# A change to a kernel

A Trainium2 kernel in raw Bass. Each change is traced through the code before it is run; then its result is given, and at the end why.

## The inputs

From the reference program:

~~~python
D_MODEL = 1024
BATCH = 1
SEQ = 128
DEPTH = 1
DEC_BATCH = 1
DEC_SEQ = 512
PAST_LEN = 128
GRID_W = 64
HG_HEADS = 4
HG_DK = 128
HG_DV = 128
HG_CHUNK = 64
DA_HEADS = 4
DA_DQK = 64
DA_DV = 2 * DA_DQK
Q_BLOCK = 128
N_EXPERTS = 16
EC_CAPACITY = 2
D_FF_EXPERT = 1024
ROPE_BASE = 10000.0
EPS = 1e-6
HG_W = HG_HEADS * HG_DK
HG_WV = HG_HEADS * HG_DV
DA_WQK = DA_HEADS * 2 * DA_DQK
DA_WV = DA_HEADS * DA_DV
SPLIT_SIZES = (HG_W, HG_W, HG_W, HG_WV, HG_WV, DA_WQK, DA_WQK, DA_WV, 2 * D_MODEL)
N_IN = sum(SPLIT_SIZES)
kernel_name = 'hybrid_hgrn2_diffattn_ec_moe_diffusion_step'
_drawn_inputs = setup_inputs
def setup_inputs(seed: int = 0) -> dict:
    key = jax.random.key(seed)
    ks = jax.random.split(key, 26)
    def nrm(k, shape, s):
        return jax.random.normal(k, shape, jnp.float32) * s
    D = D_MODEL
    return {
        'x_prompt': nrm(ks[0], (BATCH, SEQ, D), 1.0),
        'x_sample': nrm(ks[1], (DEC_BATCH, DEC_SEQ, D), 1.0),
        'cache_k': nrm(ks[2], (DEC_BATCH, DEPTH, PAST_LEN, DA_HEADS, 2, DA_DQK), 1.0),
        'cache_v': nrm(ks[3], (DEC_BATCH, DEPTH, PAST_LEN, DA_HEADS, DA_DV), 1.0),
        'state_hgrn': nrm(ks[4], (DEC_BATCH, DEPTH, 2, HG_HEADS, HG_DK, HG_DV), 0.5),
        'c': nrm(ks[5], (DEC_BATCH, D), 1.0),
        'c_ctx': nrm(ks[6], (D,), 1.0),
        'norm1_w': 1.0 + nrm(ks[7], (DEPTH, D), 0.02),
        'norm2_w': 1.0 + nrm(ks[8], (DEPTH, D), 0.02),
        'w_mod': nrm(ks[9], (DEPTH, D, 6 * D), 0.5 * D ** -0.5),
        'b_mod': nrm(ks[10], (DEPTH, 6 * D), 0.02),
        'w_in': nrm(ks[11], (DEPTH, D, N_IN), D ** -0.5),
        'b_gate': nrm(ks[12], (DEPTH, 2 * D), 0.02),
        'hgrn_lb_logits': nrm(ks[13], (2, DEPTH + 1, HG_W), 0.1),
        'hgrn_norm_w': 1.0 + nrm(ks[14], (DEPTH, HG_HEADS, HG_DV), 0.02),
        'qk_norm_w': 1.0 + nrm(ks[15], (DEPTH, 2, DA_DQK), 0.02),
        'diff_lambda': nrm(ks[16], (DEPTH, 4, DA_DQK), 0.1),
        'diff_subln_w': 1.0 + nrm(ks[17], (DEPTH, DA_DV), 0.02),
        'w_branch_hgrn': nrm(ks[18], (DEPTH, HG_WV, D), HG_WV ** -0.5),
        'w_branch_attn': nrm(ks[19], (DEPTH, DA_WV, D), DA_WV ** -0.5),
        'w_out': nrm(ks[20], (DEPTH, D, D), D ** -0.5),
        'router_w': nrm(ks[21], (DEPTH, D, N_EXPERTS), D ** -0.5),
        'w_exp_gate': nrm(ks[22], (DEPTH, N_EXPERTS, D, D_FF_EXPERT), D ** -0.5),
        'w_exp_up': nrm(ks[23], (DEPTH, N_EXPERTS, D, D_FF_EXPERT), D ** -0.5),
        'w_exp_down': nrm(ks[24], (DEPTH, N_EXPERTS, D_FF_EXPERT, D), D_FF_EXPERT ** -0.5),
    }
def setup_inputs(seed=0):
    import zlib
    import numpy as np
    out = dict(_drawn_inputs(seed))
    spreads = {}
    factors = {'cache_k': 3.467,
     'cache_v': 2.863,
     'state_hgrn': 8.0,
     'norm1_w': 3.01,
     'norm2_w': 8.0,
     'b_gate': 8.0,
     'hgrn_norm_w': 8.0,
     'qk_norm_w': 2.776,
     'diff_lambda': 7.664,
     'diff_subln_w': 25.076}
    for name, (base, spread) in spreads.items():
        noise = np.random.default_rng([zlib.crc32(name.encode()), seed]).standard_normal(out[name].shape)
        drawn = base * np.exp(spread * noise) if base else spread * noise
        out[name] = jnp.asarray(drawn.astype(out[name].dtype))
    for name, factor in factors.items():
        out[name] = (out[name] * factor).astype(out[name].dtype)
    return out
~~~

## The kernel

This version passes the check below. Parts that the changes do not touch are left out, as marked.

~~~python
from contextlib import ExitStack
import concourse.bass as bass
from concourse import mybir
# ... lines 4 to 9 stand in the diff
AX_X = mybir.AxisListType.X
P = 128
D = 1024
KD = D // P
NCTX, NLAT, NPAST = 128, 512, 128
T = NCTX + NLAT
NT = T // P
H = 4
# ... lines 18 to 21 left out
EPS = 1e-6
SCALE = DQK ** -0.5
LAM_INIT = 0.2
# ... lines 25 to 37 stand in the diff
        def sem(name):
            return ctx.enter_context(nc.semaphore(name))
        N_ARENA = 30680
        arena = ctx.enter_context(nc.sbuf_tensor("arena", [P, N_ARENA], F32))[:, :]
        top = [0]
        def take(n):
            a = arena[:, top[0]:top[0] + n]
            top[0] += n
            assert top[0] <= N_ARENA, (top[0], N_ARENA)
            return a
        NRAW = 3
# ... lines 49 to 55 left out
        oh = sg_flat.rearrange("p (h t) -> p h t", h=H)
        oa = take(2560).rearrange("p (h t) -> p h t", h=H)
        mg = arena[:, o_vso + 2560:o_vso + 7680].rearrange("p (c t) -> p c t", c=8)
        const = take(K_N)
        o_st = top[0] - 512
# ... lines 61 to 67 stand in the diff
        sel = const[:, K_SEL:K_SEL + 384].rearrange("p (w n) -> p w n", w=3)
        at = [0]
        def col(n):
# ... lines 71 to 75 left out
        bgate = col(16)
# ... lines 77 to 81 left out
        subln8 = take(1)
# ... lines 83 to 94 left out
        mx = take(2)
        nm, zz = [take(2) for _ in range(2)], [take(2) for _ in range(2)]
        rz = [take(2) for _ in range(3)]
        mix = take(1)
        sso, rso = take(1), take(1)
# ... lines 100 to 105 stand in the diff
        xt = [part(0, 1024), part(1024, 1024)]
        sq1 = part(2048, 1024)
        hf = part(3072, 1024).rearrange("p (k t) -> p k t", k=KD)
        qT = part(0, 2560).rearrange("p (h t) -> p h t", h=H)
        kT = part(2560, 2560).rearrange("p (h t) -> p h t", h=H)
# ... lines 111 to 115 left out
        onb = part(11776, 128)
# ... lines 117 to 131 left out
        SC = part(9600, 768).rearrange("p (d j e) -> p d j e", d=2, j=3)
# ... lines 133 to 135 left out
        gate = part(0, 10240).rearrange("p (c t) -> p c t", c=16)
# ... lines 137 to 171 left out
        Wh = [ctx.enter_context(nc.sbuf_tensor(f"w_hi{s}", [P, 2048], F32R))[:, :] for s in range(NHL)]
        Wl = [ctx.enter_context(nc.sbuf_tensor(f"w_lo{s}", [P, 2048], F32R))[:, :] for s in range(NHL)]
        act_hi = ctx.enter_context(nc.sbuf_tensor("act_hi", [P, KD, T], F32R))[:, :, :]
        act_lo = ctx.enter_context(nc.sbuf_tensor("act_lo", [P, KD, T], F32R))[:, :, :]
# ... lines 176 to 181 left out
        def pair(n):
            return PS[:, 1024 * n:1024 * n + 1024]
        def bank(b):
            return PS[:, 512 * b:512 * b + 512]
        xpsum = pair(3).rearrange("p (k t) -> p k t", k=KD)[:, :, 0:CAP]
        def as2(a):
            return a.rearrange("p (b t) -> p b t", b=2)[:, :, 0:320]
        def halves(a):
            return a.rearrange("p (b t) -> p b t", b=2)
        full = [sem(f"psum_full{n}") for n in range(4)]
        free = [sem(f"psum_free{n}") for n in range(4)]
        ledger = [0] * 4
        USE = {}
        def use(key, pr, units=2, beside=0):
            assert key not in USE
            USE[key] = (pr, ledger[pr] - beside, ledger[pr] + units, units)
            ledger[pr] += units
        PIECES, RAWNO, SPLITNO, RELEASE = [], {}, {}, {}
        def piece(key, srcs, split=True):
            RAWNO[key] = len(PIECES)
            if split:
                SPLITNO[key] = len(SPLITNO)
            PIECES.append((key, srcs, split))
        def rows(w, c0, n, k0, k):
            return w[k0 * P:(k0 + k) * P, c0:c0 + n].rearrange("(k p) n -> p k n", p=P)
        def mod_pieces(j):
            for s in range(2):
                piece(("mod", j, s), [(0, 512, 4, rows(w_mod, 512 * j, 512, 4 * s, 4))], split=False)
        ITER = [(h, i) for h in range(H) for i in range(NT)]
        NI = len(ITER)
        STEPS = []
        for j in range(4):
            mod_pieces(j)
            STEPS.append(("mod", j))
# ... lines 216 to 261 stand in the diff
                if h + 1 < H and lv in (3, 5):
                    STEPS.append(("f", h + 1, lv // 2 - 1))
                if h + 1 < H and lv in (4, 6):
# ... lines 265 to 294 stand in the diff
        for j in LATE[2:]:
            mod_pieces(j)
            STEPS.append(("mod", j))
        STEPS.append(("top",))
        def modpair(j):
            return 3 if 6 <= j < 10 else 2
        for st in STEPS:
# ... lines 302 to 337 left out
            elif k in ("o", "oT"):
                use(st, 3)
            elif k == "states":
                h = st[1]
                use(("kT", h, 0), 3)
                use(("kT", h, 1), 3)
# ... lines 344 to 350 stand in the diff
                use(("my", c), 2 * (c % 2) + 1)
            elif k == "h2T":
                if st[1] < NT:
                    use(("h2T", st[1]), 3 if st[1] % 2 == 0 else 1)
# ... lines 355 to 359 left out
        def filled(eng, key):
            eng.wait_ge(full[USE[key][0]], USE[key][2])
        def release(ins, key):
            return ins.then_inc(free[USE[key][0]], USE[key][3])
        def begin(pe, key):
            if USE[key][1]:
                pe.wait_ge(free[USE[key][0]], USE[key][1])
        def wrote(ins, key):
            return ins.then_inc(full[USE[key][0]], USE[key][3])
        s_small = sem("s_small")
        s_late = sem("s_late")
        s_raw = [sem(f"s_raw{s}") for s in range(NRAW)]
        s_hi, s_lo = sem("s_hi"), sem("s_lo")
        s_wused = sem("s_wused")
        s_rused = sem("s_rused")
        s_x = [sem("s_xin0"), sem("s_xin1")]
        s_sq1, s_r1, s_xn, s_hf, s_hh, s_hl = (sem(n) for n in ("s_sq1", "s_r1", "s_xn", "s_hf", "s_hh", "s_hl"))
        s_cond, s_mrow, s_lbe, s_lame = sem("s_cond"), sem("s_mrow"), sem("s_lbe"), sem("s_lame")
        s_neg = sem("s_neg")
        s_pool = sem("s_pool")
        s_v = sem("s_v")
        s_sqq, s_rdq, s_rq, s_qr = sem("s_sqq"), sem("s_rdq"), sem("s_rq"), sem("s_qr")
        s_nm, s_p, s_A, s_AT = sem("s_nm"), sem("s_p"), sem("s_A"), sem("s_AT")
        s_sqo, s_ro = sem("s_sqo"), sem("s_ro")
        s_pv, s_onb, s_oaT, s_oa = sem("s_pv"), sem("s_onb"), sem("s_oaT"), sem("s_oa")
        s_sig, s_f, s_ln, s_sub, s_e, s_qk, s_attn = (sem(n) for n in ("s_sig", "s_f", "s_ln", "s_sub", "s_e", "s_qk", "s_attn"))
        s_qsilu, s_ksum = sem("s_qsilu"), sem("s_ksum")
        s_eb, s_ebl, s_ksb, s_qb, s_S, s_so = (sem(n) for n in ("s_eb", "s_ebl", "s_ksb", "s_qb", "s_S", "s_so"))
        s_sq5, s_rd5, s_r5, s_og, s_tl = sem("s_sq5"), sem("s_rd5"), sem("s_r5"), sem("s_og"), sem("s_tl")
        s_oth, s_otl, s_mgh, s_mgl, s_mg = (sem(n) for n in ("s_oth", "s_otl", "s_mgh", "s_mgl", "s_mg"))
        s_x1in, s_x1, s_sq2, s_r2, s_xn2, s_h2, s_rm, s_re, s_aff = (
            sem(n) for n in ("s_x1in", "s_x1", "s_sq2", "s_r2", "s_xn2", "s_h2", "s_rm", "s_re", "s_aff"))
        s_xrow = [sem("s_xrow0"), sem("s_xrow1")]
        s_gi, s_gt, s_kc = sem("s_gi"), sem("s_gt"), sem("s_kc")
# ... lines 394 to 399 stand in the diff
        s_icp, s_gath, s_xgT, s_xgf, s_xgh, s_xgl = (sem(n) for n in ("s_icp", "s_gath", "s_xgT", "s_xgf", "s_xgh", "s_xgl"))
        s_gt_e, s_up, s_dn, s_silu, s_a, s_aT, s_afc, s_ahi, s_alo, s_y, s_scat, s_gcp = (sem(n) for n in (
            "s_gt_e", "s_up", "s_dn", "s_silu", "s_a", "s_aT", "s_afc", "s_ahi", "s_alo", "s_y", "s_scat", "s_gcp"))
        rawfill = {}
        count = [0] * NRAW
        for n, (key, srcs, split) in enumerate(PIECES):
# ... lines 406 to 408 left out
        for key, srcs, split in PIECES:
            if not split:
                modno[key] = len(modno) + 1
        used, nw, nr = {}, 0, 0
        for key, _, _ in PIECES:
# ... lines 414 to 420 left out
            elif k in ("tok", "out"):
                if key[2] == 0:
                    nw += 1
                    used[key] = (s_wused, nw)
                else:
                    used[key] = (full[2], USE[(k, key[1], 4)][2])
            elif k == "f":
                used[key] = (full[1], USE[("f", key[1], 1)][2])
# ... lines 429 to 435 stand in the diff
        def landed(eng, key):
            eng.wait_ge(s_raw[RAWNO[key] % NRAW], rawfill[key])
        def rawv(key):
            return raw[RAWNO[key] % NRAW]
        def hl(key):
# ... lines 441 to 472 stand in the diff
        @block.sync
        def _(sp):
            small = [
                (const, A["const"]),
                (cols, A["cols"]),
# ... lines 478 to 481 left out
            for dst, src in small[0:2]:
                sp.dma_start(dst, src).then_inc(s_small, 16)
            def load(n):
                key, srcs, split = PIECES[n]
                if n >= NRAW:
                    old = PIECES[n - NRAW][0]
                    if old in SPLITNO:
                        sp.wait_ge(s_lo, SPLITNO[old] + 1)
                    else:
                        sp.wait_ge(*used[old])
                for off, cols, k, src in srcs:
                    dst = raw[n % NRAW][:, off:off + cols * k].rearrange("p (k n) -> p k n", k=k)
                    sp.dma_start(dst, src).then_inc(s_raw[n % NRAW], 16)
# ... lines 495 to 498 left out
            def load_brow(j):
                sp.dma_start((brow11 if j == 11 else brow)[0:1, :], A["b_mod"][0:1, 512 * j:512 * j + 512]).then_inc(s_brow11 if j == 11 else s_brow, 16)
# ... lines 501 to 505 left out
            for dst, src in small[2:]:
                sp.dma_start(dst, src).then_inc(s_late, 16)
# ... lines 508 to 512 left out
            for n in range(8, len(PIECES) - 1):
                if n == out_at["nk"]:
                    sp.wait_ge(s_qr, 2 * NT)
                    sp.dma_start(new_k[0, 0].rearrange("t h m d -> t (h m d)"), kctx).then_inc(s_nk, 16)
                    for d in range(2):
                        sp.dma_start(state0[:, d], A["state_hgrn"][0, 0, d].rearrange("h k e -> k h e")).then_inc(s_st0, 16)
# ... lines 519 to 528 stand in the diff
                        sp.dma_start(x1[:, i, :], x_tile[i]).then_inc(s_x1in, 16)
                    sp.dma_start(router, A["router_w"][0].rearrange("(k p) e -> p k e", p=P)).then_inc(s_x1in, 16)
            filled(sp, ("g1", 5, 1))
            load_brow(10)
            load_brow(11)
# ... lines 534 to 541 left out
            def epiece(w, e, k, slot):
                src = w[bass.ds(e, 1), bass.ts(k, 2 * P), :].rearrange("a (k p) n -> p (a k) n", p=P)
                sp.dma_start(eraw[slot].rearrange("p (k n) -> p k n", k=2), src).then_inc(s_er[slot], 16)
# ... lines 545 to 547 left out
            for n in range(8):
                if n == NRE - NRAW:
                    sp.wait_ge(s_lo, len(SPLITS))
                    sp.wait_ge(*used[("mod", LATE[-1], 1)])
# ... lines 552 to 574 left out
        def _(pool):
# ... lines 576 to 637 left out
        def _(act):
# ... lines 639 to 649 left out
            def hi(key):
                n, w = SPLITNO[key], width(key)
                landed(act, key)
                if n >= NHL:
                    act.wait_ge(*used[SPLITS[n - NHL]])
                a.activation(hl(key)[0][:, 0:w], rawv(key)[:, 0:w], ACT.Copy).then_inc(s_hi, 1)
            def evac(dst, key, func=ACT.Copy, src=None, **kw):
                filled(act, key)
                release(a.activation(dst, src, func, **kw), key)
            def da_exp(n):
                h, i = ITER[n]
                nk = 640 if i else 128
                act.wait_ge(s_nm, n + 1)
                for m in range(2):
                    filled(act, ("s", n, m))
# ... lines 665 to 674 stand in the diff
                        for c in range(2):
                            evac(G1[:, c, 512 * (j - 4):512 * (j - 3)], ("g1", j, c), src=bank(4))
                    if j in (10, 11):
                        act.wait_ge(s_mgl, 8)
                        evac(G2s[0:CAP, 512 * (j - 10):512 * (j - 9)], ("g2", j), src=bank(4)[0:CAP, :])
                elif k == "xT":
                    i = st[1]
                    act.wait_ge(s_hf, i + 1)
                    a.activation(act_hi[:, :, P * i:P * i + P], hf, ACT.Copy).then_inc(s_hh, 1)
                    if i + 2 < NT:
                        square_x(i + 2)
                elif k == "tok" and st[2] == 1:
                    g = st[1]
                    for i in range(NT):
                        key = ("tok", g, i)
                        if g < 2:
# ... lines 691 to 693 left out
                            a.activation(sqq, bank(i), ACT.Square).then_inc(s_sqq, 1)
# ... lines 695 to 702 left out
                elif k == "qkT":
                    act.wait_ge(s_hl, NT)
# ... lines 705 to 707 left out
                elif k == "da":
# ... lines 709 to 717 left out
                    if 0 <= n - 1 < NI:
# ... lines 719 to 721 left out
                        a.activation(sqo, bank(6)[:, 0:P], ACT.Square, scale=rz[(n - 1) % 3][:, 0:1], accum_out=sso).then_inc(s_sqo, 1)
                    if 0 <= n < NI:
                        nk = 640 if ITER[n][1] else 128
                        if n:
                            act.wait_ge(s_pv, n)
# ... lines 727 to 734 stand in the diff
                        act.wait_ge(s_scan, h)
                        filled(act, ("diag", h - 1))
                    evac(halves(Fb[:, d, :]), st, ACT.Sigmoid, src=as2(pair(d)))
# ... lines 738 to 744 left out
                elif k == "lev":
                    h, lv = st[1], st[2]
                    act.wait_ge(s_sub, LEVELS * h + lv + 1)
                    a.activation(E[lv % 2], E[lv % 2], ACT.Exp).then_inc(s_e, 1)
                elif k == "prep":
                    h = st[1]
                    act.wait_ge(s_qk, LEVELS * (h + 1))
# ... lines 752 to 760 left out
                elif k == "sq":
                    h = st[1]
                    filled(act, ("o", h))
                    a.activation(sq5, pair(3)[:, 0:T], ACT.Square).then_inc(s_sq5, 1)
# ... lines 765 to 781 stand in the diff
                        act.wait_ge(s_mg, 8)
                        for c in range(8):
                            a.activation(act_hi[:, c, :], mg[:, c, :], ACT.Copy).then_inc(s_mgh, 1)
# ... lines 785 to 795 left out
            def xhi(e):
                act.wait_ge(s_xgf, e + 1)
                a.activation(xh, xgt3, ACT.Copy).then_inc(s_xgh, 1)
            def ahi(e):
                act.wait_ge(s_aT, e + 1)
                a.activation(ah, xpsum, ACT.Copy).then_inc(s_ahi, 1)
# ... lines 802 to 814 left out
            def ehi_at(e, j):
                act.wait_ge(s_er[(j + 2) % NRE], (e * 2 + (j - 4) // 6 + 1) * 16)
                act.wait_ge(s_eu, e * 12 + (j - 6))
                a.activation(Wh[(j + 2) % NHL], eraw[(j + 2) % NRE], ACT.Copy).then_inc(s_eh, 1)
# ... lines 819 to 838 left out
        def _(dve):
# ... lines 840 to 851 left out
            def lo(key):
                n, w = SPLITNO[key], width(key)
                dve.wait_ge(s_hi, n + 1)
                h_, l_ = hl(key)
                v.tensor_tensor(l_[:, 0:w], rawv(key)[:, 0:w], h_[:, 0:w].bitcast(F32), ALU.subtract).then_inc(s_lo, 1)
# ... lines 857 to 870 left out
            def norm_q(g, i):
# ... lines 872 to 878 left out
                release(v.tensor_tensor(q3, bank(i).rearrange("p (g e) -> p g e", g=8), r, ALU.mult), ("tok", g, i))
                read(("tok", g, i))
                dve.wait_ge(free[i // 2], USE[("tok", g, i)][2])
# ... lines 882 to 902 left out
            def da_comb(n):
                nk = 640 if ITER[n][1] else 128
                dve.wait_ge(free[1], USE[("s", n, 1)][2])
                dve.wait_ge(free[0], USE[("s", n, 0)][2])
# ... lines 907 to 910 left out
                v.scalar_tensor_tensor(out=p0, in0=p1, scalar=mix, in1=p0, op0=ALU.mult, op1=ALU.add).then_inc(s_A, 1)
                own(s_A)
# ... lines 913 to 919 stand in the diff
                return a.rearrange("p (g b) -> p g b", b=128 >> lv)
            def part_of(a, lv, second):
                half = 64 >> lv
                b = blocks(a, lv)
                return b[:, :, half:2 * half] if second else b[:, :, 0:half]
            def sub(h, lv):
                half = 64 >> lv
# ... lines 927 to 934 left out
                v.tensor_tensor(part_of(e[:, 1, :], lv, 1), rb, b[:, :, half:2 * half], ALU.subtract).then_inc(s_sub, 1)
                own(s_sub)
            def place(h, lv):
                nb, half = 1 << lv, 64 >> lv
                for d in range(2):
                    filled(dve, ("lev", h, lv, d))
                    out = attn.rearrange("p (c g b) -> p c g b", c=NT, g=nb)
# ... lines 942 to 948 stand in the diff
            link(v.tensor_tensor(lbt[:, :, 0, :], lbl[:, :, 0, :], lbs, ALU.subtract))
            v.tensor_tensor(lbt[:, :, 1, :], lbl[:, :, 1, :], lbs, ALU.subtract).then_inc(s_lbt, 1)
# ... lines 951 to 954 left out
            v4 = lamv.rearrange("p (a b) e -> p a b e", b=2)
            link(v.tensor_tensor(lamp, v4[:, :, 0, :], v4[:, :, 1, :], ALU.mult))
# ... lines 957 to 966 stand in the diff
                    release(v.tensor_tensor(modc[:, 4 * j:4 * j + 4, :], src, bcol[:, 4 * j:4 * j + 4].unsqueeze(2).broadcast_to([P, 4, 2]),
                                            ALU.add), ("modcol", j))
                    read(("modcol", j))
                    if j in (3, 9):
                        dve.wait_ge(free[modpair(j)], USE[("modcol", j)][2])
                        a_, n_, q0 = (A1, n1c, 8) if j == 3 else (A2, n2c, 32)
                        link(v.scalar_tensor_tensor(out=a_, in0=modc[:, q0:q0 + 8, :], scalar=1.0,
                                                    in1=n_.unsqueeze(2).broadcast_to([P, 8, 2]), op0=ALU.add, op1=ALU.mult))
                elif k == "xT":
# ... lines 976 to 978 left out
                    if i:
                        dve.wait_ge(s_hh, i)
                        dve.wait_ge(s_hl, i)
# ... lines 982 to 984 left out
                    dve.wait_ge(free[3], USE[("xT", i)][2])
# ... lines 986 to 990 left out
                    v.tensor_tensor(act_lo[:, :, P * i:P * i + P], hf, act_hi[:, :, P * i:P * i + P].bitcast(F32),
                                    ALU.subtract).then_inc(s_hl, 1)
# ... lines 993 to 1000 left out
                elif k == "da":
                    n_ = st[1]
                    if n_ == -1:
                        v.tensor_scalar(subln8, subln, 1.0 - LAM_INIT, None, ALU.mult).then_inc(s_tbl, 1)
# ... lines 1005 to 1049 left out
                elif k == "lev":
# ... lines 1051 to 1058 left out
                    half = 64 >> lv
# ... lines 1060 to 1090 left out
                elif k == "states":
# ... lines 1092 to 1094 left out
                    for d in range(2):
                        filled(dve, ("U", h, d))
                        U = bank(4 + d).rearrange("p (s e) -> p s e", s=4)
                        v.tensor_copy(SO[:, d, :], U[:, 0, :]).then_inc(s_so, 1)
                        own(s_so)
                        for j in range(3):
                            c = 1 + j if d == 0 else 4 - j
                            at = P * c + (P - 1 if d == 0 else 0)
                            old = state0[:, d, h, :] if j == 0 else SC[:, d, j - 1, :]
# ... lines 1104 to 1109 left out
                elif k == "sq":
# ... lines 1111 to 1119 left out
                    dve.wait_ge(free[3], USE[("o", h)][2])
                    v.tensor_tensor(g3, g3, sg[:, h], ALU.mult).then_inc(s_og, 1)
                    own(s_og)
                elif k == "mrg":
                    c = st[1]
                    if c == 0:
                        for q in range(8):
                            dve.wait_ge(s_oth, q + 1)
                            v.tensor_tensor(act_lo[:, q, :], (oh, oa)[q // 4][:, q % 4, :], act_hi[:, q, :].bitcast(F32),
                                            ALU.subtract).then_inc(s_otl, 1)
                            own(s_otl)
# ... lines 1131 to 1136 stand in the diff
                    filled(dve, ("my", c))
                    release(v.tensor_tensor(halves(mt[1]), as2(pair(USE[("my", c)][0])), halves(gate[:, 8 + c, :]), ALU.mult), ("my", c))
                    read(("my", c))
                    for b in ("mx", "my"):
                        dve.wait_ge(free[USE[(b, c)][0]], USE[(b, c)][2])
# ... lines 1142 to 1149 left out
                elif k == "out" and st[2] == 1:
                    nh = st[1]
                    if nh == 0:
                        dve.wait_ge(s_x1in, 16 * (NT + 1))
                        dve.wait_ge(free[2], USE[("g1", 5, 1)][2])
                    for i in range(NT):
# ... lines 1156 to 1159 left out
                        dve.wait_ge(free[i // 2], USE[("out", nh, i)][2])
# ... lines 1161 to 1163 left out
                elif k == "h2T":
# ... lines 1165 to 1169 left out
                    if i < NT:
# ... lines 1171 to 1174 left out
                        h2_, pr = h2[i % 2], USE[("h2T", i)][0]
# ... lines 1176 to 1275 left out
        def _(pe):
            t = nc.tensor
            def mm3(out, s, m, start, stop):
                (sh, sl), (mh, ml) = s, m
                t.matmul(out, sh, mh, start=start, stop=False)
                t.matmul(out, sh, ml, start=False, stop=False)
                return t.matmul(out, sl, mh, start=False, stop=stop)
# ... lines 1283 to 1285 left out
            def rows_group(kind, g, s):
                key = (kind, g, s)
                pe.wait_ge(s_lo, SPLITNO[key] + 1)
                wh, wl = both(key, 4)
                for i in range(NT):
                    if s == 0:
                        begin(pe, (kind, g, i))
                    for kk in range(4):
# ... lines 1294 to 1296 left out
                        tok = slice(P * i, P * i + P)
# ... lines 1298 to 1302 left out
            def columns(pr, wh, wl, a0, nk):
                for b in range(2):
                    ins = column_half(pr, b, wh, wl, a0, nk)
                return ins
            def column_half(pr, b, wh, wl, a0, nk):
                tok = slice(320 * b, 320 * b + 320)
# ... lines 1309 to 1325 left out
            for n, st in enumerate(STEPS):
                k = st[0]
                if k == "mod":
# ... lines 1329 to 1346 left out
                    else:
# ... lines 1348 to 1351 left out
                        for w_ in ((0, 1) if j < 6 else (2,)):
# ... lines 1353 to 1355 left out
                            bias = brow11 if j == 11 else brow
# ... lines 1357 to 1364 left out
                elif k == "split":
                    pe.wait_ge(s_hl, NT)
# ... lines 1367 to 1376 left out
                elif k == "da":
                    n_ = st[1]
                    if n_ == -1:
                        pe.wait_ge(free[3], USE[("qkT", 1, NT - 1)][2])
# ... lines 1381 to 1383 left out
                    if 0 <= n_ - 1 < NI:
                        h, i = ITER[n_ - 1]
                        nt = NT if i else 1
                        if n_ >= 2:
                            pe.wait_ge(s_onb, n_ - 1)
                        pe.wait_ge(free[2], USE[("AT", n_ - 1)][2])
                        for j in range(nt):
                            hs = slice(P * h, P * h + P)
# ... lines 1392 to 1409 stand in the diff
                    wh, wl = (w[:, 1024 * d:1024 * d + 1024].rearrange("p (k n) -> p k n", k=8) for w in hl(("f", h)))
                    if b == 0:
                        begin(pe, ("f", h, d))
                    ins = column_half(d, b, wh, wl, 0, 8)
                    if b == 1:
                        wrote(ins, ("f", h, d))
                elif k == "pq":
                    _, h, b = st
                    pe.wait_ge(s_lo, SPLITNO[("q", h)] + 1)
                    wh, wl = both(("q", h), 8)
# ... lines 1420 to 1424 left out
                elif k == "diag":
# ... lines 1426 to 1428 left out
                    for c in range(NT):
                        tok = slice(P * c, P * c + P)
                        ins = t.matmul(pair(1)[:, tok], Fb[:, 0, tok], qh[:, tok], start=True, stop=True)
                    wrote(ins, st)
                elif k == "lev":
                    h, lv = st[1], st[2]
                    pe.wait_ge(s_qk, LEVELS * h + lv + 1)
# ... lines 1436 to 1442 left out
                elif k == "states":
# ... lines 1444 to 1451 left out
                    for d in range(2):
                        begin(pe, ("U", h, d))
                        pe.wait_ge(free[3], USE[("kT", h, d)][2])
# ... lines 1455 to 1457 left out
                elif k == "o":
# ... lines 1459 to 1462 left out
                    pe.wait_ge(free[2], USE[("U", h, 1)][2])
                    for c in range(NT):
                        tok = slice(P * c, P * c + P)
# ... lines 1466 to 1472 left out
                elif k == "oT":
                    h = st[1]
                    pe.wait_ge(s_og, h + 1)
                    begin(pe, ("oT", h))
                    for c in range(NT):
# ... lines 1478 to 1489 stand in the diff
                        if c == 0:
                            pe.wait_ge(s_otl, 4 * b + 4)
                        key = ("br", b, c // 4)
                        pe.wait_ge(s_lo, SPLITNO[key] + 1)
                        wh, wl = (w[:, :, P * (c % 4):P * (c % 4) + P] for w in both(key, 4))
# ... lines 1495 to 1531 left out
            def piece_mm(pr, ready, sl, hi_, lo_, j):
                pe.wait_ge(s_el, ready)
                wh, wl = (w[sl].rearrange("p (k n) -> p k n", k=2) for w in (Wh, Wl))
# ... lines 1535 to 1585 left out
def tables():
# ... lines 1587 to 1591 left out
    for lv in range(LEVELS):
        half = 64 >> lv
        for j in range(64):
            same = s // (2 * half) == j // half
# ... lines 1596 to 1602 stand in the diff
    ang = np.stack([(tok // 64).astype(np.float32)[:, None] * f, (tok % 64).astype(np.float32)[:, None] * f], 1)
    co, si = np.cos(ang), np.sin(ang)
    co = np.stack([co, co], 2).reshape(4, P, 64)
    si = np.stack([-si, si], 2).reshape(4, P, 64)
# ... lines 1607 to 1622 left out
def kernel(**inputs):
# ... lines 1624 to 1628 left out
    arrays, A = {}, {}
    for name in _INS:
        a = _np.ascontiguousarray(inputs[name])
        arrays[f"in_{name}_dram"] = a
        A[name] = nc.dram_tensor(f"in_{name}_dram", a.shape, _mybir.dt.from_np(a.dtype), kind="ExternalInput").ap()
# ... lines 1634 to 1636 left out
    for name, a in laid.items():
        arrays[name + "_dram"] = a
        A[name] = nc.dram_tensor(name + "_dram", a.shape, F32, kind="ExternalInput").ap()
    outs = []
    for i, (shape, dtype) in enumerate(_OUTS):
        dt = _mybir.dt.from_np(_np.dtype(dtype))
        outs.append(nc.dram_tensor(f"out_{i}_dram", shape, dt, kind="ExternalOutput").ap())
# ... lines 1644 to 1646 left out
~~~

## The check

Each version is built for the chip and then run in the instruction-level simulator with its race detector on. The run must end, and the outputs must be finite and agree with the reference within bounds. A version can fail by a data race, a semaphore race, a deadlock, NaN or inf, wrong values, a read of memory that it has not written, or a refusal by the build. The simulator fills memory that was never written with NaN and refuses most reads of bytes that still belong to an earlier tile.

## Change 1, to the kernel above

~~~diff
--- before.py
+++ after.py
@@ -4,6 +4,7 @@
 F32 = mybir.dt.float32
 F32R = mybir.dt.float32r
 U32 = mybir.dt.uint32
+U8 = mybir.dt.uint8
 I32 = mybir.dt.int32
 ALU = mybir.AluOpType
 ACT = mybir.ActivationFunctionType
@@ -25,13 +26,14 @@
 LEVELS = 7
 C_HQ, C_FF, C_FB, C_HI, C_HG, C_DQ, C_DK, C_DV, C_GL = (512 * i for i in range(9))
 TOK = [C_DQ, C_DK, C_DV, C_HI, C_HG]
-K_ID, K_MASK, K_RESET, K_SEL, K_COS, K_SIN = 0, 128, 128 + 14 * 64, 1664, 2048, 2304
+K_ID, K_MASK, K_RESET, K_SEL, K_COS, K_SIN = 0, 128, 352, 992, 1376, 1632
 K_N = K_SIN + 256
 K_COLS = 245
 def fused_step(nc, A, outs):
     y_prompt, y_sample, new_k, new_v, new_state = outs
     xn_rows = nc.dram_tensor("xn_rows", (T, D), F32, kind="Internal").ap()
     y_rows = nc.dram_tensor("y_rows", (T, D), F32, kind="Internal").ap()
+    gl_raw = nc.dram_tensor("gl_raw", (16, P, T), F32, kind="Internal").ap()
     w_in, w_mod = A["w_in"][0], A["w_mod"][0]
     x_tile = [A["x_prompt"][0]] + [A["x_sample"][0, i * P:(i + 1) * P, :] for i in range(4)]
     with ExitStack() as ctx:
@@ -61,7 +63,7 @@
         take(512)
         cols = take(K_COLS)
         ident = const[:, K_ID:K_ID + 128]
-        masks = const[:, K_MASK:K_MASK + 14 * 64].rearrange("p (d l j) -> p d l j", d=2, l=LEVELS)
+        masks = const[:, K_MASK:K_MASK + 224].bitcast(U8).rearrange("p (d l j) -> p d l j", d=2, l=LEVELS)
         reset = const[:, K_RESET:K_RESET + T]
         cosT = const[:, K_COS:K_COS + 256].rearrange("p (i e) -> p i e", i=4)
         sinT = const[:, K_SIN:K_SIN + 256].rearrange("p (i e) -> p i e", i=4)
@@ -100,6 +102,7 @@
         ss5, rs5 = take(5), take(5)
         rmx, rzz, rrz = take(5), take(5), take(5)
         mrow = take(512)
+        gst = [take(320) for _ in range(2)]
         state0 = arena[:, o_st:o_st + 1024].rearrange("p (d h e) -> p d h e", d=2, h=H)
         def part(base, n):
             return X[:, base:base + n]
@@ -216,46 +219,83 @@
         for i in range(NT):
             STEPS.append(("xT", i))
         STEPS.append(("split",))
+        def gl_piece(c):
+            piece(("gl", c), [(0, 256, 8, rows(w_in, C_GL + 256 * c, 256, 0, 8))])
+        def head_pieces(h):
+            piece(("f", h), [(0, 128, 8, rows(w_in, C_FF + 128 * h, 128, 0, 8)), (1024, 128, 8, rows(w_in, C_FB + 128 * h, 128, 0, 8))])
+            piece(("q", h), [(0, 128, 8, rows(w_in, C_HQ + 128 * h, 128, 0, 8))])
+        def br_piece(b, n):
+            w = A[("w_branch_hgrn", "w_branch_attn")[b]][0]
+            piece(("br", b, n), [(0, 512, 4, rows(w, 512 * n, 512, 0, 4))])
+        def out_piece(n, s):
+            piece(("out", n, s), [(0, 512, 4, rows(A["w_out"][0], 512 * n, 512, 4 * s, 4))])
+        def split(*key):
+            STEPS.append(("sp", key))
         for g in range(5):
             for s in range(2):
                 piece(("tok", g, s), [(0, 512, 4, rows(w_in, TOK[g], 512, 4 * s, 4))])
-                STEPS.append(("tok", g, s))
-                if s == 0 and g in (1, 2):
-                    STEPS.append(("qkT", g - 1))
+        for c in range(5):
+            gl_piece(c)
+        head_pieces(0)
+        head_pieces(1)
+        gl_piece(5)
+        head_pieces(2)
+        mod_pieces(6)
+        gl_piece(6)
+        head_pieces(3)
+        mod_pieces(7)
+        gl_piece(7)
+        br_piece(0, 0)
+        br_piece(1, 0)
+        mod_pieces(8)
+        br_piece(0, 1)
+        mod_pieces(9)
+        mod_pieces(4)
+        br_piece(1, 1)
+        mod_pieces(5)
+        for n in range(2):
+            for s in range(2):
+                out_piece(n, s)
+        order = [k for k, _, sp in PIECES if sp]
+        for key in order[0:2]:
+            split(*key)
+        for n in range(10):
+            g, s = n // 2, n % 2
+            split(*order[n + 2])
+            STEPS.append(("tok", g, s))
+            if s == 0 and g in (1, 2):
+                STEPS.append(("qkT", g - 1))
+        def half(k, pr):
+            STEPS.append(("gl", k // 2, k % 2, pr))
+        def drain(k):
+            STEPS.append(("glv", k // 2, k % 2))
+        at_da = {2: ("gl", 2), 6: ("gl", 3), 10: ("gl", 4), 14: ("f", 0), 18: ("q", 0)}
         STEPS.append(("da", -1))
         for n in range(NI + 2):
             STEPS.append(("da", n))
-        def head_pieces(h):
-            piece(("f", h), [(0, 128, 8, rows(w_in, C_FF + 128 * h, 128, 0, 8)), (1024, 128, 8, rows(w_in, C_FB + 128 * h, 128, 0, 8))])
-            piece(("q", h), [(0, 128, 8, rows(w_in, C_HQ + 128 * h, 128, 0, 8))])
-        def gl_piece(c):
-            piece(("gl", c), [(0, 256, 8, rows(w_in, C_GL + 256 * c, 256, 0, 8))])
-        head_pieces(0)
-        head_pieces(1)
-        mod_pieces(6)
-        head_pieces(2)
-        mod_pieces(7)
-        head_pieces(3)
-        mod_pieces(8)
-        gl_piece(0)
-        gl_piece(1)
-        mod_pieces(9)
-        gl_piece(2)
-        gl_piece(3)
-        mod_pieces(4)
-        gl_piece(4)
-        gl_piece(5)
-        mod_pieces(5)
-        gl_piece(6)
-        gl_piece(7)
+            if 1 <= n - 1 <= 20:
+                drain(n - 2)
+            if n in at_da:
+                split(*at_da[n])
+            if 1 <= n <= 20:
+                half(n - 1, 3)
         def projections(h):
             return [("pf", h, 0, 0), ("pf", h, 0, 1), ("pf", h, 1, 0), ("pf", h, 1, 1), ("pq", h, 0), ("pq", h, 1)]
-        STEPS += projections(0)[0:2] + [("f", 0, 0)] + projections(0)[2:4] + [("f", 0, 1)] + projections(0)[4:6]
+        split("f", 1)
+        STEPS += projections(0)[0:2] + [("f", 0, 0)] + projections(0)[2:4] + [("f", 0, 1)]
+        split("q", 1)
+        STEPS += projections(0)[4:6]
         STEPS += [("fa", 0, 0), ("fa", 0, 1), ("q", 0)]
+        split("gl", 5)
         STEPS += [("pre", 0), ("diag", 0)]
+        LEVEL_SPLITS = {(0, 4): ("f", 2), (0, 6): ("q", 2), (1, 0): ("gl", 6), (1, 4): ("f", 3), (1, 6): ("q", 3), (2, 0): ("gl", 7),
+                        (2, 4): ("br", 0, 0), (2, 6): ("br", 1, 0), (3, 0): ("br", 0, 1)}
         for h in range(H):
             todo = projections(h + 1) if h + 1 < H else []
+            k0 = 20 + 4 * h
             for lv in range(LEVELS):
+                if (h, lv) in LEVEL_SPLITS:
+                    split(*LEVEL_SPLITS[h, lv])
                 STEPS.append(("lev", h, lv))
                 if todo:
                     STEPS.append(todo.pop(0))
@@ -265,30 +305,44 @@
                     STEPS.append(("fa", h + 1, lv // 2 - 2))
                 if lv == 0:
                     if h:
-                        STEPS += [("sq", h - 1), ("oT", h - 1)]
+                        STEPS.append(("sq", h - 1))
+                        drain(k0 - 1)
+                        STEPS.append(("oT", h - 1))
                     STEPS.append(("dattn", h))
+            if h + 1 < H:
+                half(k0, 1)
             STEPS.append(("prep", h))
             if h + 1 < H:
+                drain(k0)
                 STEPS.append(("q", h + 1))
-            STEPS += [("mod", 6 + h), ("states", h), ("o", h)]
+            STEPS.append(("mod", 6 + h))
+            if h + 1 < H:
+                half(k0 + 1, 1)
+                drain(k0 + 1)
+            STEPS.append(("states", h))
+            if h + 1 < H:
+                half(k0 + 2, 1)
+                drain(k0 + 2)
+            STEPS.append(("o", h))
             if h + 1 < H:
                 STEPS += [("pre", h + 1), ("diag", h + 1)]
+                half(k0 + 3, 0)
             else:
-                STEPS += [("sq", h), ("oT", h)]
+                STEPS += [("mod", 4), ("sq", h), ("oT", h)]
         LATE = [4, 5, 10, 11]
         for c in range(8):
-            STEPS.append(("gl", 2 * c))
-            STEPS.append(("gl", 2 * c + 1))
-            if c in (1, 3):
-                STEPS.append(("mod", LATE[c // 2]))
-        for c in range(8):
-            if c % 4 == 0:
-                for b, w in enumerate((A["w_branch_hgrn"][0], A["w_branch_attn"][0])):
-                    piece(("br", b, c // 4), [(0, 512, 4, rows(w, 512 * (c // 4), 512, 0, 4))])
             STEPS.append(("mrg", c))
+            if c == 3:
+                split("br", 1, 1)
+                split("out", 0, 0)
+                STEPS.append(("mod", 5))
         for n in range(2):
             for s in range(2):
-                piece(("out", n, s), [(0, 512, 4, rows(A["w_out"][0], 512 * n, 512, 4 * s, 4))])
+                if (n, s) == (0, 0):
+                    split("out", 0, 1)
+                    split("out", 1, 0)
+                if (n, s) == (0, 1):
+                    split("out", 1, 1)
                 STEPS.append(("out", n, s))
         for i in range(NT + 1):
             STEPS.append(("h2T", i))
@@ -344,7 +398,11 @@
                 use(("U", h, 0), 2, 1)
                 use(("U", h, 1), 2, 1, 1)
             elif k == "gl":
-                use(st, st[1] % 2)
+                pr = st[3]
+                if pr == 3:
+                    use(("gl", st[1], st[2]), pr)
+                else:
+                    use(("gl", st[1], st[2]), pr, 1, 1)
             elif k == "mrg":
                 c = st[1]
                 use(("mx", c), 2 * (c % 2))
@@ -394,6 +452,8 @@
         s_nk, s_nv, s_st, s_yrow, s_yout = (sem(n) for n in ("s_nk", "s_nv", "s_st", "s_yrow", "s_yout"))
         s_st0, s_go = sem("s_st0"), sem("s_go")
         s_brow, s_brow11, s_lbt, s_scan = sem("s_brow"), sem("s_brow11"), sem("s_lbt"), sem("s_scan")
+        s_gst = [sem("s_gst0"), sem("s_gst1")]
+        s_gin = [sem(f"s_gin{c}") for c in range(8)]
         s_icq, s_xgm, s_rt, s_ebl2, s_tbl = (sem(n) for n in ("s_icq", "s_xgm", "s_rt", "s_ebl2", "s_tbl"))
         s_er = [sem(f"s_er{s}") for s in range(NRE)]
         s_eh, s_el, s_eu = sem("s_eh"), sem("s_el"), sem("s_eu")
@@ -429,7 +489,8 @@
             elif k == "q":
                 used[key] = (full[0], USE[key][2])
             elif k == "gl":
-                used[key] = (full[1], USE[("gl", 2 * key[1] + 1)][2])
+                pr, _, made, _ = USE["gl", 2 * key[1] + 1, 1]
+                used[key] = (full[pr], made)
             elif k == "br":
                 c = 4 * key[2] + 3
                 used[key] = (full[USE[("my", c)][0]], USE[("my", c)][2])
@@ -441,32 +502,16 @@
             s = SPLITNO[key] % NHL
             return Wh[s], Wl[s]
         SPLITS = [k for k, _, sp in PIECES if sp]
-        AHEAD = 2
-        before = {}
-        nxt = 0
-        for n, st in enumerate(STEPS):
-            k = st[0]
-            last = None
-            ahead = AHEAD
-            if k in ("tok", "out"):
-                last = SPLITNO[st]
-            elif k == "pf" and st[2] == 0 and st[3] == 0:
-                last, ahead = SPLITNO[("f", st[1])], 1
-            elif k == "pq" and st[2] == 0:
-                last, ahead = SPLITNO[("q", st[1])], 1 if st[1] < H - 1 else 0
-            elif k == "lev" and st[1] == H - 1 and st[2] in (3, 5):
-                last, ahead = SPLITNO[("gl", st[2] // 2 - 1)], 0
-            elif k == "gl" and st[1] % 2 == 0:
-                last = SPLITNO[("gl", st[1] // 2)]
-            elif k == "mrg" and st[1] % 4 == 0:
-                last = SPLITNO[("br", 1, st[1] // 4)]
-            todo = []
-            if last is not None:
-                while nxt < len(SPLITS) and nxt <= last + (ahead if k != "mrg" else 1):
-                    todo.append(SPLITS[nxt])
-                    nxt += 1
-            before[n] = todo
-        assert nxt == len(SPLITS)
+        assert [st[1] for st in STEPS if st[0] == "sp"] == SPLITS
+        def gl_bank(c, b):
+            pr = USE["gl", c, b][0]
+            return bank(7) if pr == 3 else bank(2 * pr + b)
+        oaT = pair(2)[:, 640:640 + P]
+        def oa_made(eng, n):
+            if n + 2 < NI:
+                filled(eng, ("AT", n + 2))
+            else:
+                eng.wait_ge(s_oaT, n + 3 - NI)
         def width(key):
             return 1024 if key[0] == "q" else 2048
         block = ctx.enter_context(nc.Block())
@@ -519,10 +564,22 @@
                 if n == out_at["nv"]:
                     sp.wait_ge(free[USE[("tok", 2, 0)][0]], USE[("tok", 2, 0)][2])
                     sp.dma_start(new_v[0, 0].rearrange("t h d -> t (h d)"), vd[:, 0, :]).then_inc(s_nv, 16)
-                if n in (RAWNO[("gl", 2)], RAWNO[("gl", 4)]):
-                    filled(sp, ("o", H - 1) if n == RAWNO[("gl", 2)] else ("g1", 4, 1))
-                    load_brow(4 if n == RAWNO[("gl", 2)] else 5)
+                if n == RAWNO[("br", 1, 1)]:
+                    filled(sp, ("o", H - 1))
+                    load_brow(4)
+                    for b in range(2):
+                        sp.wait_ge(s_gst[b], 16 * 16)
+                    for c in range(8):
+                        sp.dma_start(gate[:, c::8, :], gl_raw[c::8].rearrange("j p t -> p j t")).then_inc(s_gin[c], 16)
+                if n == RAWNO[("out", 0, 0)]:
+                    filled(sp, ("g1", 4, 1))
+                    load_brow(5)
                 load(n)
+                old = PIECES[n - NRAW][0]
+                if old[0] == "gl":
+                    for k in range(4 * old[1], 4 * old[1] + 4):
+                        sp.wait_ge(free[USE["gl", k // 2, k % 2][0]], USE["gl", k // 2, k % 2][2])
+                        sp.dma_start(gl_raw[k // 2, :, 320 * (k % 2):320 * (k % 2) + 320], gst[k % 2]).then_inc(s_gst[k % 2], 16)
                 if n == RAWNO[("out", 0, 0)]:
                     sp.wait_ge(s_mg, 8)
                     for i in range(NT):
@@ -665,10 +722,10 @@
                     release(a.activation(pm[n % 2][m][:, 0:nk], pair(m)[:, 0:nk], ACT.Exp, scale=SCALE,
                                          bias=nm[n % 2][:, m:m + 1], accum_out=zz[n % 2][:, m:m + 1]), ("s", n, m))
             for n, st in enumerate(STEPS):
-                for key in before[n]:
-                    hi(key)
                 k = st[0]
-                if k == "mod":
+                if k == "sp":
+                    hi(st[1])
+                elif k == "mod":
                     j = st[1]
                     evac(mrow[0:2, :], ("modrow", j), src=bank(2 * modpair(j))[0:2, :])
                     if j in (4, 5):
@@ -727,8 +784,8 @@
                         evac(ATs[:, 0:nk], ("AT", n), src=pair(2)[:, 0:nk])
                     if n >= 2:
                         h, i = ITER[n - 2]
-                        act.wait_ge(s_oaT, n - 1)
-                        a.activation(oa[:, h, P * i:P * i + P], bank(7)[:, 0:P], ACT.Copy, scale=subln8).then_inc(s_oa, 1)
+                        oa_made(act, n - 2)
+                        a.activation(oa[:, h, P * i:P * i + P], oaT, ACT.Copy, scale=subln8).then_inc(s_oa, 1)
                 elif k == "f":
                     h, d = st[1], st[2]
                     if h and d == 0:
@@ -765,17 +822,20 @@
                 elif k == "oT":
                     h = st[1]
                     evac(oh[:, h, :], ("oT", h), src=pair(3)[:, 0:T], scale=hnw[:, h:h + 1])
-                elif k == "gl":
-                    c = st[1]
-                    if c == 0:
-                        act.wait_ge(s_so, 2 * H)
-                    evac(halves(gate[:, c, :]), st, ACT.Sigmoid, src=as2(pair(c % 2)), bias=bgate[:, c:c + 1])
+                elif k == "glv":
+                    _, c, b = st
+                    if c:
+                        act.wait_ge(s_gst[b], 16 * c)
+                    filled(act, ("gl", c, b))
+                    release(a.activation(gst[b], gl_bank(c, b)[:, 0:320], ACT.Identity, bias=bgate[:, c:c + 1]), ("gl", c, b))
                 elif k == "mrg":
                     if st[1] == 0:
-                        filled(act, ("gl", 15))
-                        filled(act, ("gl", 14))
+                        act.wait_ge(s_hl, NT)
+                        filled(act, ("q", H - 1))
                         for c in range(8):
                             a.activation(act_hi[:, c, :], (oh, oa)[c // 4][:, c % 4, :], ACT.Copy).then_inc(s_oth, 1)
+                    act.wait_ge(s_gin[st[1]], 16)
+                    a.activation(gate[:, st[1]::8, :], gate[:, st[1]::8, :], ACT.Sigmoid).then_inc(s_sig, 1)
                     if st[1] == 7:
                         filled(act, ("my", 7))
                         filled(act, ("my", 6))
@@ -913,7 +973,7 @@
             def da_norm(n):
                 dve.wait_ge(s_ro, n + 1)
                 if n:
-                    dve.wait_ge(s_oaT, n)
+                    oa_made(dve, n - 1)
                 v.tensor_scalar(onb, bank(6)[:, 0:P], rso, rz[n % 3][:, 0:1], ALU.mult, ALU.mult).then_inc(s_onb, 1)
                 own(s_onb)
             def blocks(a, lv):
@@ -942,7 +1002,7 @@
                     out = out[:, :, :, half:2 * half] if d == 0 else out[:, :, :, 0:half]
                     msk = masks[:, d, lv, :].rearrange("p (c g j) -> p c g j", c=1, g=nb).broadcast_to([P, NT, nb, half])
                     src = bank(4 + 2 * (lv % 2) + d)[:, 0:320].rearrange("p (c g j) -> p c g j", c=NT, g=nb)
-                    release(v.copy_predicated(out, msk.bitcast(I32), src), ("lev", h, lv, d))
+                    release(v.copy_predicated(out, msk, src), ("lev", h, lv, d))
                     read(("lev", h, lv, d))
             dve.wait_ge(s_small, 32)
             link(v.tensor_tensor(lbs, lbl[:, :, 0, :], lbl[:, :, 1, :], ALU.max))
@@ -957,10 +1017,10 @@
             v.tensor_reduce(lam[:, 0:2], lamp, AX_X, ALU.add).then_inc(s_lame, 1)
             own(s_lame)
             for n, st in enumerate(STEPS):
-                for key in before[n]:
-                    lo(key)
                 k = st[0]
-                if k == "mod" and st[1] not in LATE:
+                if k == "sp":
+                    lo(st[1])
+                elif k == "mod" and st[1] not in LATE:
                     j = st[1]
                     filled(dve, ("modcol", j))
                     src = bank(2 * modpair(j) + 1)[:, 0:8].rearrange("p (q c) -> p q c", c=2)
@@ -1131,6 +1191,7 @@
                         dve.wait_ge(s_st, 16 * H)
                     if c:
                         dve.wait_ge(s_mg, c)
+                    dve.wait_ge(s_sig, c + 1)
                     filled(dve, ("mx", c))
                     release(v.tensor_tensor(halves(mt[0]), as2(pair(USE[("mx", c)][0])), halves(gate[:, c, :]), ALU.mult), ("mx", c))
                     read(("mx", c))
@@ -1392,18 +1453,21 @@
                             vals_ = vd[:, 0, hs] if i == 0 else (vd[:, 1 + j, hs] if j < 4 else cv[:, hs])
                             ins = t.matmul(bank(6)[:, 0:P], ATs[:, P * j:P * j + P], vals_, start=j == 0, stop=j == nt - 1)
                         ins.then_inc(s_pv, 1)
+                    if n_ > 2:
+                        pe.wait_ge(s_oa, n_ - 2)
                     if 0 <= n_ < NI:
                         nt = NT if ITER[n_][1] else 1
                         pe.wait_ge(s_A, n_ + 1)
                         begin(pe, ("AT", n_))
                         for j in range(nt):
                             ins = t.transpose(pair(2)[:, P * j:P * j + P], pm[n_ % 2][0][:, P * j:P * j + P], ident)
-                        wrote(ins, ("AT", n_))
                     if n_ >= 2:
                         pe.wait_ge(s_onb, n_ - 1)
-                        if n_ > 2:
-                            pe.wait_ge(s_oa, n_ - 2)
-                        t.transpose(bank(7)[:, 0:P], onb, ident).then_inc(s_oaT, 1)
+                        ins = t.transpose(oaT, onb, ident)
+                    if 0 <= n_ < NI:
+                        wrote(ins, ("AT", n_))
+                    elif n_ >= NI:
+                        ins.then_inc(s_oaT, 1)
                 elif k == "pf":
                     _, h, d, b = st
                     pe.wait_ge(s_lo, SPLITNO[("f", h)] + 1)
@@ -1478,12 +1542,15 @@
                         ins = t.transpose(pair(3)[:, P * c:P * c + P], og[:, P * c:P * c + P], ident)
                     wrote(ins, ("oT", h))
                 elif k == "gl":
-                    c = st[1]
+                    _, c, b, _ = st
                     key = ("gl", c // 2)
                     pe.wait_ge(s_lo, SPLITNO[key] + 1)
                     wh, wl = (w[:, :, P * (c % 2):P * (c % 2) + P] for w in both(key, 8))
-                    begin(pe, st)
-                    wrote(columns(c % 2, wh, wl, 0, 8), st)
+                    begin(pe, ("gl", c, b))
+                    tok = slice(320 * b, 320 * b + 320)
+                    for kk in range(8):
+                        ins = mm3(gl_bank(c, b)[:, 0:320], (wh[:, kk, :], wl[:, kk, :]), (act_hi[:, kk, tok], act_lo[:, kk, tok]), kk == 0, kk == 7)
+                    wrote(ins, ("gl", c, b))
                 elif k == "mrg":
                     c = st[1]
                     for b in range(2):
@@ -1596,7 +1663,7 @@
             second = (s % (2 * half)) >= half
             m[:, 0, lv, j] = same & ~second
             m[:, 1, lv, j] = same & second
-    c[:, K_MASK:K_MASK + 14 * 64] = m.reshape(P, -1)
+    c[:, K_MASK:K_MASK + 224] = np.ascontiguousarray(m.reshape(P, -1).astype(np.uint8)).view(np.float32)
     c[:, K_RESET:K_RESET + T] = (np.arange(T) % P != 0)
     f = np.float32(10000.0) ** (-np.arange(16, dtype=np.float32) / np.float32(16))
     tok = np.arange(NLAT)
~~~

### Trace

1. The diff in order, no judgement.
   - U8 is added. The K_ offsets shrink, and `masks` becomes a U8 view of 224 words.
   - `gl_raw` (16,P,T) is added in DRAM, and `gst` is two 320-column SBUF buffers.
   - PIECES is reordered. STEPS gains `sp`, half-chunk `gl` (c, b, pair) and `glv`; `mod` 4 and 5 move.
   - `use` for gl takes pair 3, or one unit of pair 1 or 0 with `beside` 1.
   - Semaphores `s_gst[2]` and `s_gin[8]` are added; `used` for gl changes.
   - `before`/AHEAD go; `gl_bank`, `oaT` (pair 2, columns 640:768) and `oa_made` arrive.
   - Sync: brow loads move, gate is loaded from `gl_raw`, and `gst` is stored after `load(n)`.
   - ACT: `sp`, `glv`, and Sigmoid on gate in `mrg`. DVE: `sp`, and a wait on `s_sig`. PE: the oaT transpose moves, and gl is done in halves.
   - `tables()` writes the mask as bytes.

2. Constant layout. Mask: 14*64 = 896 bytes = 224 words, so 128+224 = 352 = K_RESET. Then 352+640 = 992 = K_SEL, 992+384 = 1376 = K_COS, 1376+256 = 1632 = K_SIN, and K_N = 1888. The old K_N was 2304+256 = 2560, so 672 columns are saved and `gst` takes 640. `o_st = top[0] - 512` still covers cos and sin. The table writes `.astype(np.uint8)).view(np.float32)`, which gives P x 224 words and matches the view. Space and layout close.

3. Mask operand. `copy_predicated(out, msk, src)` now takes a U8 mask whose elements are 0 or 1, one per j. A 1-byte dtype may start anywhere (the Trainium skill's SBUF page). The logical indices d, l, j are unchanged. No fault shows here.

4. oaT bank. Pair 2 starts at column 2048, so columns 640:768 of it lie in bank 5 at 128:256. AT uses 0:640, that is bank 4 and bank 5 columns 0:128. Question: does the next AT overwrite an oaT still being read? PE now waits `s_oa >= n_-2` before AT n_, and at step n_-1 the ACT copy of oaT is increment number n_-2. That closes the overwrite. For the last two trips (n = 20, 21), `oa_made` waits `s_oaT >= n+3-NI`; n-2 = 18 gives 1 and 19 gives 2, matching the two increments from the `n_ >= NI` arm.

5. Piece numbers, needed for the Sync loop. Mods 0..3 take 0..7 and tok takes 8..17. gl0..gl4 are 18..22, f0 23, q0 24, f1 25, q1 26, gl5 27, f2 28, q2 29, mod6 s=0 30, mod6 s=1 31, gl6 32, f3 33, q3 34, mod7 35 and 36, gl7 37, br(0,0) 38, br(1,0) 39, mod8 40 and 41.

6. Sync's new store. After `load(n)`, `old = PIECES[n - NRAW][0]`; if it is gl, then for k in `4*old[1]` to `4*old[1]+3` it runs `sp.wait_ge(free[...])` and starts the DMA from `gst`. NRAW = 3. These waits stand on the same queue as all later weight loads, so the question is whether the halves waited for need a piece not yet loaded.

7. First trip: n = 21 loads gl3, then waits k = 0..3. Half k is issued at da k+1 and drained at da k+2, so k = 3 drains at da 5. The `sp` steps up to there are gl0 and gl1 (before tok) and gl2 at da 2 (piece 20, already loaded). Progress is possible. ACT's `s_gst[b] >= 16*c` needs only the store of the preceding column, which Sync issues in the same k order.

8. Middle trips. n = 22 waits k = 4..7, drained by da 9; `sp` gl3 at da 6 needs piece 21, loaded. n = 23 waits k = 8..11, drained by da 13; gl4 at da 10 needs 22, loaded. n = 24 waits 12..15, drained by da 17; f0 at da 14 needs 23, loaded. n = 25 waits 16..19, drained at da 21; q0 at da 18 needs 24, loaded. All five close.

9. n = 26..29 load q1, gl5, f2 and q2; their slot waits are on s_lo of f0, q0, f1 and q1, all split by the end of the head 0 projections. n = 30 loads mod6 s=0 after the s_lo of gl5, whose split stands after ("q", 0). Then `old` is gl5, so Sync waits for k = 20, 21, 22, 23.

10. Where those halves stand in STEPS for h = 0, with k0 = 20: `half(k0, 1)`, `prep`, `drain(k0)`, `q` 1, then `STEPS.append(("mod", 6 + h))`, and only then `half(k0 + 1, 1)` with `drain(k0 + 1)`. So k = 20 is made and drained before mod 6; k = 21 is made by PE after mod 6 and drained by ACT after mod 6's `evac(mrow[0:2, :], ("modrow", j), ...)`.

11. What mod 6 needs: `mod_pieces(j)` cuts w_mod by rows, `rows(w_mod, 512 * j, 512, 4 * s, 4)`, so s=0 holds k tiles 0..3 and s=1 holds 4..7. A full product over D = 1024 needs both. The s=1 piece is number 31, and the only printed load for it is `load(31)`, the next trip of the same Sync loop. PE's waits for mod are in lines left out, but a correct contraction cannot finish without piece 31 landed.

12. Could Sync's wait on k = 21 be met otherwise? k = 21 uses pair 1 with one unit, and its target is the ledger after itself. Between k = 20 and k = 21 no pair 1 use occurs, since `modpair(6)` is 3. Prior pair 1 releases sum to one unit less than the target, and the missing unit is `release(... ("gl", c, b))` in `glv` for c = 10, b = 1. ACT reaches that only past ("mod", 6).

13. The cycle: Sync, inside trip n = 30, waits for free[1] from glv(10,1). ACT waits for modrow 6 before it. PE waits for piece 31 in mod 6 before making half 21. Piece 31 is behind Sync's wait. DVE offers no way out, as it neither loads pieces nor drains gl. The suspicion does not close; it holds on every schedule.

14. The same shape recurs: gl6 (32) is stored after load(35), mod7 s=0, while mod 7 needs 36 and stands before half 25; gl7 (37) is stored after load(40), mod8 s=0, while mod 8 needs 41 and stands before half 29.

15. Other places, briefly. The gate DMA waits `filled(sp, ("o", H - 1))` and 256 on each `s_gst`, while `sq` and `oT` of head 3 may still use scratch in X; where sq5 and og lie is in lines left out, so a race there stays open. Gate then goes through one Sigmoid per column pair, and DVE waits `s_sig >= c+1`; whether left-out lines raise `s_sig` earlier is not printed. Both come after the stop at step 13.

16. Weighing: the cycle in head 0 is certain and occurs before the gate load, so it is met first. The run is forecast to stop with Sync, PE and ACT waiting on one another around mod 6.

Verdict before the run: it deadlocks (chance of passing: 5 in 100).

### Result

The version deadlocked.

~~~text
DeadlockException: Deadlock detected!
simulate(): machine quiescent with 29 timeline(s) still parked — deadlock:
  Core 0: PE waits for SP, SP waits for ACT, ACT waits for PE.
  The program has branches, so an instruction said to be still to come may never run.
  Core 0: PE is stuck at I-6168 (Matmult, kernel.py:1399): s_raw1 (Sem111) is 192 and must be >= 208. SP I-182 (DMACopy, kernel.py:539) would add 16, but comes 3 instructions after I-176, where SP is stuck; 8 more instructions would add to it.
  Core 0: SP is stuck at I-176 (DMACopy, kernel.py:582): psum_free1 (Sem105) is 57 an
~~~

## Trying a fix

Step 13 found this cycle. PE lacks piece 31: `s_raw1` is 192, not 208. SP, parked at I-176, short on `psum_free1` (57, text then cut), withholds that load; ACT waits for PE. A store lag of NRAW is too short; the last half also needs piece gl+5.

~~~diff
--- before.py
+++ after.py
@@ -576,5 +576,5 @@
                     load_brow(5)
                 load(n)
-                old = PIECES[n - NRAW][0]
+                old = PIECES[n - NRAW - 2][0]
                 if old[0] == "gl":
                     for k in range(4 * old[1], 4 * old[1] + 4):
~~~

Stores of gl5, gl6 and gl7 now follow loads 32, 37 and 42, which cover both mod pieces and the split ahead of the fourth drain. The early stores follow loads 23 to 27, whose splits come before the drain that reuses `gst`, and every column is stored before piece 47 waits for 256. The risk left is a fault hidden until now: the gate load against scratch of `sq` and `oT`, or the `s_sig` count. Chance of passing: 72 in 100.

The patched version failed with a data race.

~~~text
RaceCondition: Single-core race (core 0)
READ(arena) without proper synchronization with prior op WRITE(arena) which is Activation instruction #288, but this READ is only synchronized with Activation instructions through #287.
Prior Instruction I-1435 : ACT Activation out=[dt.float32@arena_set+23168:[[30680, 128], [1, 640]]] in=[dt.float32@ps_set+3072:[[4096, 128], [1, 640]], 0, dt.float32@arena_set+28867:[[30680, 128], [1, 1]], 0] func=ActivationFunctionType.Copy  update:S[psum_free3]+=2
Current Instruction I-1441 : ACT Activation out=[dt.float32r@act_hi_set+1920:[[5120, 128], [1, 640]]] in=[dt.float32@arena_set+23168:[[30680, 128], [1, 640]], 0, 1, 0] func=ActivationFunctionType.Copy  update:S[s_oth]++1
~~~

### A second try, on top of the first

The first fault is gone; the run shows another that it hid. I-1435 is the `oT` evacuation of head 3: ACT writes 640 columns of `oh` and adds 2 to `psum_free3`. I-1441, marked `s_oth`, is the `mrg` copy for c = 3 (column 1920 = 3 * 640 of `act_hi`) and reads the same columns at 23168. The message calls the read ordered only through Activation 287, while the write is 288. Queue order does not count. The old version had later gate products and waited on `("gl", 15)` and `("gl", 14)`, which likely carried that order; the change put `filled(act, ("q", H - 1))` there, and that product precedes head 3's levels. A repair has to make ACT see its evacuation complete. `free[3]` at the `oT` target says exactly that, and covers the earlier heads too.

~~~diff
--- before.py
+++ after.py
@@ -833,4 +833,5 @@
                         act.wait_ge(s_hl, NT)
                         filled(act, ("q", H - 1))
+                        act.wait_ge(free[3], USE[("oT", H - 1)][2])
                         for c in range(8):
                             a.activation(act_hi[:, c, :], (oh, oa)[c // 4][:, c % 4, :], ACT.Copy).then_inc(s_oth, 1)
~~~

The target is the pair 3 ledger after `oT` of head 3, and the last units are the +2 of I-1435 itself, so the wait orders every copy after the write and cannot block: ACT has already issued that release. Later pair 3 releases follow it through `begin`. The gate loads probably ran before this point without complaint. What remains is the `s_sig` count, if left-out lines raise it earlier, and faults further on in `mrg`. Chance of passing: 76 in 100.

The patched version passed the check.

The run confirms both patches together, in the simulator only; the patched version was not run on a chip. Both faults are cured. The first patch starts each group of stores two loads later. The second holds even the first copies of `oh` until head 3's `oT` evacuation has completed. The order that the second try calls likely can be read in the printed lines: in the old version PE's `begin` for `("gl", 14)` waited for the release of `("gl", 12)`, which ACT issued after head 3's `oT` evacuation. In the first try, "whose splits" can only mean the splits that loads 23 to 27 wait for, those of pieces 20 to 24; the split of piece 23 itself stands at da 14, after `gst` was first reused. The order for the gate loads and the `s_sig` count raised no complaint.

## Why change 1 failed

First fault: a wait on Sync holds back each load behind it, so no wait may depend on a product that needs one of those loads. This comes from the code and from the Trainium skill's DMA page, where the issuing sequencer waits. Before the change Sync stored no gate halves, so no load stood behind a wait for their drains. A chip would hang too; this was not run.

Second fault: two instructions of one engine (ScalarE or VectorE) that write and then read the same bytes need a wait on a completed semaphore or an explicit drain between them, even on one queue. The race report applies this to ScalarE. The Trainium skill's VectorE page reports stale reads between two consecutive VectorE instructions with no semaphore between them, and a stale ScalarE accumulator output. On a chip the three copies issued before the reading one may hide it; nothing guarantees that. The earlier wait on the last gl products stood after all `oT` evacuations and ordered them: PE made those products only after `begin` had seen ACT's releases of earlier gl products, issued after the evacuations. A wait on the last q product cannot, since it was made one head earlier.

The trace in hindsight. The forecast of a deadlock was right. Steps 9 to 13 decided it, and they hold. Step 11 rested on left-out PE waits and argued from the contraction; the message settles it. Step 12's sum over pair 1 rests partly on left-out `use` lines. Step 7 puts the splits of gl0 and gl1 before tok; they stand before its last two steps, which changes nothing in the argument.

Step 14's repeats, gl6 at load 35 and gl7 at load 40, are the same fault; with the patched lag of 5 their stores fall after loads 37 and 42, past pieces 36 and 41 and past the splits that precede the last drains.

Step 15 doubted the gate load and the `s_sig` count; the patched version keeps those printed lines and passes the simulator. The trace did not ask what the removed waits on `("gl", 15)` and `("gl", 14)` had ordered for ACT's reads of `oh`, and that was the second fault.

To carry over. When stores that wait for consumers are placed on the queue that also issues later loads, list for each store the last piece its producers and the steps before them need, and check that this piece is already issued. When a wait is replaced, list every write that the old one ordered, the engine's own writes included.
